# A change to a kernel

A Trainium2 kernel in raw Bass. Each change is traced through the code before it is run; then its result is given, and at the end why.

## The inputs

From the reference program:

~~~python
D_MODEL = 1024
BATCH = 1
SEQ = 256
DEPTH = 2
GRID_W = 64
CTX_LEN = 256
CHUNK = 64
SHORT_CONV = 3
GLA_HEADS = 4
GLA_DK = 128
GLA_DV = 256
GLA_GATE_RANK = 16
GLA_GATE_TAU = 16.0
SSD_HEADS = 16
SSD_HEADDIM = 64
SSD_STATE = 128
SSD_GROUPS = 2
DT_MIN = 0.001
DT_MAX = 0.1
CONF_CH = D_MODEL
CONF_KERNEL = 31
GDN_HEADS = 8
GDN_DK = 128
GDN_DV = 128
N_EXPERTS = 16
EC_CAPACITY = 2
EXPERT_FF = D_MODEL
GLA_QK = GLA_HEADS * GLA_DK
GLA_V = GLA_HEADS * GLA_DV
SSD_INNER = SSD_HEADS * SSD_HEADDIM
SSD_BC = SSD_GROUPS * SSD_STATE
GDN_QK = GDN_HEADS * GDN_DK
GDN_V = GDN_HEADS * GDN_DV
AB_SPLITS = (GLA_QK, GLA_QK, GLA_V, GLA_V, 2 * GLA_GATE_RANK, SSD_INNER, SSD_INNER, SSD_BC, SSD_BC, 2 * SSD_HEADS)
IN_AB = 2 * GLA_QK + 2 * GLA_V + 2 * GLA_GATE_RANK + 2 * SSD_INNER + 2 * SSD_BC + 2 * SSD_HEADS
AB_MIX = GLA_V + SSD_INNER
CD_SPLITS = (CONF_CH, CONF_CH, GDN_QK, GDN_QK, GDN_V, GDN_V, 2 * GDN_HEADS, 2 * GDN_HEADS)
CD_MIX = CONF_CH + GDN_V
~~~

The reference program's inputs, by name, type and shape:

~~~text
x: float32 [1, 256, 1024]
c: float32 [1, 1024]
ctx: float32 [1, 256, 1024]
c_ctx: float32 [1024]
mod_w: float32 [2, 1024, 6144]
mod_b: float32 [2, 6144]
norm1_g: float32 [2, 1024]
norm2_g: float32 [2, 1024]
ab_w_in: float32 [1, 1024, 5696]
ab_b_in: float32 [1, 5696]
ab_w_out: float32 [1, 2048, 1024]
ab_b_out: float32 [1, 1024]
gla_w_gate2: float32 [1, 2, 16, 512]
gla_b_gate2: float32 [1, 2, 512]
gla_norm_g: float32 [1, 1024]
ssd_conv_w: float32 [1, 3, 1536]
ssd_conv_b: float32 [1, 1536]
ssd_dt_bias: float32 [1, 2, 16]
ssd_a_log: float32 [1, 2, 16]
ssd_d: float32 [1, 16]
ssd_norm_g: float32 [1, 1024]
cd_w_in: float32 [1, 1024, 6176]
cd_b_in: float32 [1, 6176]
cd_w_out: float32 [1, 2048, 1024]
cd_b_out: float32 [1, 1024]
conf_dw_w: float32 [1, 31, 1024]
conf_dw_b: float32 [1, 1024]
conf_ln_g: float32 [1, 1024]
conf_ln_b: float32 [1, 1024]
gdn_conv_w: float32 [1, 3, 3072]
gdn_a_log: float32 [1, 2, 8]
gdn_dt_bias: float32 [1, 2, 8]
gdn_norm_g: float32 [1, 1024]
moe_router: float32 [2, 1024, 16]
moe_w1: float32 [2, 16, 1024, 1024]
moe_w3: float32 [2, 16, 1024, 1024]
moe_w2: float32 [2, 16, 1024, 1024]
final_norm_g: float32 [1024]
~~~

## The kernel

This version passes the check below. Parts that the changes do not touch are left out, as marked.

~~~python
from contextlib import ExitStack
import concourse.bass as bass
from concourse import mybir
ALU = mybir.AluOpType
ACT = mybir.ActivationFunctionType
F32 = mybir.dt.float32
I32 = mybir.dt.int32
BF16 = mybir.dt.bfloat16
AX = mybir.AxisListType
P = 128
D = 1024
KD = D // P
# ... lines 13 to 18 left out
SH = 16
CK = 31
GW, ROWS = 64, SEQ // 64
PADW = GW + CK - 1
E, CAP = 16, 32
Q = E // 4
TINY = 1e-30
COLS = [("mod_b0", 48), ("mod_b1", 48), ("norm1", 16), ("norm2", 16), ("final", 8), ("cvec", 16),
        ("ab_b", 45), ("ab_bout", 8), ("gla_bg", 8), ("gla_g", 8), ("ssd_cw", 36), ("ssd_cb", 12),
        ("ssd_g", 8), ("ssd_dtb", 1), ("ssd_alog", 1), ("cd_b", 49), ("cd_bout", 8), ("conf_w", 248),
        ("conf_b", 8), ("conf_g", 8), ("conf_bb", 8), ("gdn_cw", 72), ("gdn_g", 8), ("gdn_dtb", 1),
        ("gdn_alog", 1)]
COL_AT = {}
NCOLS = 0
for _name, _width in COLS:
    COL_AT[_name] = NCOLS
    NCOLS += _width
AB_GLA = [("small", 0)] + [("q", i) for i in range(4)] + [("k", i) for i in range(4)] \
    + [("v", i) for i in range(8)] + [("r", i) for i in range(8)]
# ... lines 38 to 43 stand in the diff
    g = mod(0, 0)
    g += [("gla", 8 * i, 1) for i in range(4)]
    g += mod(0, 1)
    g += [("ssd", 8 * i, 1) for i in range(3)]
    g += mod(0, 2)
# ... lines 49 to 56 stand in the diff
RING = 3
MOE_ORDER = [("w1", 0, 0), ("w1", 0, 1), ("w3", 0, 0), ("w3", 0, 1), ("w1", 1, 0), ("w1", 1, 1),
             ("w3", 1, 0), ("w3", 1, 1), ("w2", 0, 0), ("w2", 1, 0), ("w2", 0, 1), ("w2", 1, 1)]
# ... lines 60 to 68 stand in the diff
def hybrid_backbone(nc, A, out):
    rg = Ring()
    with ExitStack() as ctx:
        def sem(name):
            return ctx.enter_context(nc.semaphore(name))
        def sb(name, shape, dt=F32, stack=ctx):
            return stack.enter_context(nc.sbuf_tensor(name, shape, dt))
        bank01 = ctx.enter_context(nc.psum_tensor("bank01", [P, 2, 512], F32))
        bank23 = ctx.enter_context(nc.psum_tensor("bank23", [P, 2, 512], F32))
        ps = [bank01[:, 0, :], bank01[:, 1, :], bank23[:, 0, :], bank23[:, 1, :]] \
            + [ctx.enter_context(nc.psum_tensor(f"bank{i}", [P, 512], F32))[:, :] for i in range(4, 8)]
        ring = sb("ring", [P, RING, 4, 2048])
        x = sb("x", [P, KD, T])
        hT = sb("hT", [P, KD, T])
        cols = sb("cols", [P, NCOLS])
        modT = sb("modT", [P, 2, 12, 4, 2])
        afac = sb("afac", [P, 2, 2, KD, 2])
        ident = sb("ident", [P, P])
        ones = sb("ones", [P, P])
# ... lines 88 to 100 left out
        def mod(layer, part, k, s):
            return modT[:, layer, 2 * part + k // 4, k % 4, s:s + 1]
# ... lines 103 to 162 left out
        with ExitStack() as st:
# ... lines 164 to 190 left out
            def spaces(flat, *shapes):
                got, at = [], 0
                for n, width in shapes:
                    got.append([flat[:, at + width * i:at + width * i + width] for i in range(n)])
                    at += n * width
                return got
            lent = ring[:, rg.first["moe1"] % RING, :, :].rearrange("p j n -> p (j n)")
# ... lines 198 to 210 left out
        landed = [sem(f"landed{i}") for i in range(RING)]
# ... lines 212 to 214 left out
        S = {}
        def sg(name):
            if name not in S:
                S[name] = sem(name)
            return S[name]
        block = ctx.enter_context(nc.Block())
        def prime(eng, name):
            for _ in range(2):
# ... lines 223 to 225 left out
        def load_experts(sp, first, layer):
            with sp.Fori(0, Q) as q:
                for gi in range(len(MOE_ORDER)):
                    s = (first + gi) % RING
                    sp.wait_ge(w_used, 12 * q + first + gi - RING + 1)
                    sp.dma_start(ring[:, s, :, :].rearrange("p j n -> p (j n)"),
                                 A["moe_w"][layer, bass.ds(12 * q + gi, 1)].rearrange("g p n -> p (g n)")).then_inc(landed[s], 16)
        def load_group(sp, n, stage, i):
            s = n % RING
            if stage.startswith("mod"):
                layer, r = int(stage[3]), int(stage[4])
                w = A["mod_w"][layer].rearrange("(k p) n -> p k n", p=P)
                for g in range(4):
                    cb = 4 * r + g
                    sp.dma_start(ring[:, s, g, :].rearrange("p (k n) -> p k n", k=4),
                                 w[:, 4 * i:4 * i + 4, 512 * cb:512 * cb + 512]).then_inc(landed[s], 16)
            elif stage in ("gla", "ssd", "cd"):
                w = A["cd_w"] if stage == "cd" else A["ab_w"]
                base, count = {"gla": (0, 25), "ssd": (25, 20), "cd": (0, 49)}[stage]
                m = min(8, count - i)
                sp.dma_start(ring[:, s, :, :].rearrange("p a (b n) -> p (a b) n", b=2)[:, 0:m, :],
                             w[base + i:base + i + m].rearrange("c p n -> p c n")).then_inc(landed[s], 16)
            elif stage in ("about", "cdout"):
                w = A["ab_wo"] if stage == "about" else A["cd_wo"]
                sp.dma_start(ring[:, s, :, :], w[i:i + 4].rearrange("c p n -> p c n")).then_inc(landed[s], 16)
        GLA_KINDS = {"small": ("plain", False, True), "q": ("plain", False, True), "k": ("plain", False, True),
                     "v": ("plain", True, True), "r": ("silu", False, True)}
        SSD_KINDS = {"z": ("silu", False, True), "xs": ("conv", True, True), "bm": ("conv", True, True),
                     "cm": ("conv", False, True)}
        CD_KINDS = {"small": ("plain", False, True), "gb": ("gate", False, False), "ga": ("glu", False, False),
                    "og": ("silu", False, False), "q": ("conv", True, False), "k": ("conv", True, True), "v": ("conv", True, True)}
        counts = {"tile": 0, "turn": 0, "conv": 0}
        def plan(stage, tiles, kinds, bias, bias0):
# ... lines 259 to 265 stand in the diff
                counts["tile"] += 1
                counts["turn"] += turn
                counts["conv"] += how == "conv"
            return made
        PLAN = {"gla": plan("gla", AB_GLA, GLA_KINDS, "ab_b", 0), "ssd": plan("ssd", AB_SSD, SSD_KINDS, "ab_b", len(AB_GLA)),
                "cd": plan("cd", CD_ALL, CD_KINDS, "cd_b", 0)}
        def conv_pad(p):
            return (cpad2 if p["group"] >= rg.first["cd"] else cpad)[:, p["conv"] % 2]
        def conv_sum(p):
            return (cacc2 if p["group"] >= rg.first["cd"] else cacc)[:, p["conv"] % 2, :]
        def turn_source(p):
            if p["kind"] == "bm":
                return bmc[:, p["i"], :]
            if p["how"] == "conv":
                return conv_sum(p)
            return e1[:, :] if p["turn"] % 2 == 0 else e3[:, :]
        conv_turn = [p["turn"] for made in PLAN.values() for p in made if p["conv"] is not None]
        def heads(ap):
            return ap.rearrange("p (c a b) -> p c a b", a=2, b=64)
        def edge(d):
            return P - 1 if d == 0 else 0
        def used(layer, q, gi):
            return rg.first[f"moe{layer}"] + 12 * q + gi + 1
        def gathered(layer, streams, q, b):
            return 16 * layer + 2 * len(streams) * q + b
        @block.sync
        def _(sp):
            sp.dma_start(cols[:, :], A["cols"]).then_inc(consts_in, 16)
            sp.dma_start(x[:, :, :], A["xT"].rearrange("(k p) t -> p k t", p=P)).then_inc(consts_in, 16)
            for n, (stage, i, dmas) in enumerate(rg.groups):
                if stage in ("moe0", "moe1"):
                    if i == 0:
                        if stage == "moe1":
                            sp.wait_ge(sg("gdn_O"), KD)
                        load_experts(sp, n, int(stage[3]))
                    continue
                if n >= RING:
                    sp.wait_ge(w_used, n - RING + 1)
                load_group(sp, n, stage, i)
            sp.wait_ge(sg("out_ready"), 1)
            sp.dma_start(out.rearrange("(k p) t -> p k t", p=P), hT[:, :, SEQ:T]).then_inc(sg("out_written"), 16)
            sp.wait_ge(sg("out_written"), 16)
        @block.tensor
        def _(pe):
# ... lines 310 to 316 stand in the diff
                else:
                    pe.wait_ge(sg("mod_row_copied"), 3 * layer + r)
                for kh in range(2):
                    group_in(first + kh)
                    w = slot(first + kh).rearrange("p g (k n) -> p g k n", k=4)
                    for k in range(4):
                        for g in range(4):
                            last = mm(ps[6][32 * g:32 * g + 32, :], act_c[:, 4 * kh + k, :], w[:, g, k, :],
                                      start=(kh == 0 and k == 0), stop=(kh == 1 and k == 3),
# ... lines 326 to 331 stand in the diff
                else:
                    pe.wait_ge(sg("mod_added"), 3 * layer + r)
                    if r == 0:
                        pe.wait_ge(sg("norm_ms"), 2)
# ... lines 336 to 341 stand in the diff
                    pe.wait_ge(sg("norm_squares2" if j % 2 else "norm_squares"), 4 * i + j // 2 + 1)
                    last = mm(ps[7][:, 0:cw], ones[:, :], hT[:, k, T - cw:T], start=(j == 0), stop=(j == KD - 1))
                last.then_inc(sg("norm_sums"), 1)
            def gla_gate(n):
                h, d = n // 2, n % 2
                if n == 0:
                    pe.wait_ge(consts_in, 64)
                    pe.wait_ge(sg("proj_evacuated"), 1)
# ... lines 350 to 357 stand in the diff
                            group_in(p["group"])
                        if p["no"] >= 4:
                            pe.wait_ge(sg("proj_evacuated"), p["no"] - 3)
                        w = slot(p["group"]).rearrange("p a (b k c) -> p (a b) k c", b=2, k=KD)[:, p["place"]]
                        for k in range(KD):
                            if j == 0 and ready is not None:
                                pe.wait_ge(sg("h_ready"), ready + k + 1)
                            last = mm(ps[p["no"] % 4][:, p["c0"]:T], w[:, k, :], hT[:, k, p["c0"]:T],
                                      start=(k == 0), stop=(k == KD - 1))
                        last.then_inc(sg("proj_done"), 1)
                        if p["last"]:
                            pe.drain().then_inc(w_used, 1)
                    if gates and j % 3 == 1 and j < 24:
                        gates(j // 3)
                    if j >= lag and made[j - lag]["turn"] is not None:
                        p = made[j - lag]
                        m = p["turn"]
                        pe.wait_ge(sg("turn_ready"), m + 1)
                        if m >= 2:
                            pe.wait_ge(sg("turn_copied"), m - 1)
                        src = turn_source(p)
                        for t in range(p["c0"] // P, NT):
                            last = nc.tensor.transpose(ps[4 + m % 2][:, t * P:(t + 1) * P], src[:, t * P:(t + 1) * P], ident[:, :])
                        last.then_inc(sg("turn_done"), 1)
# ... lines 382 to 430 left out
            def ssd_gates():
                pe.wait_ge(sg("gate_cums"), 1)
                pe.wait_ge(sg("proj_evacuated"), len(PLAN["gla"]) + len(PLAN["ssd"]))
# ... lines 434 to 480 left out
                        with pe.Fori(0, 3) as pair:
                            for hp in range(2):
                                decays(k0 + 2 * pair + 2 + hp, hp)
                            for hp in range(2):
                                outputs(k0 + 2 * pair + hp, hp, lambda t: xs_t[:, bass.ds(pair + 4 * g, 1), t, :])
                        for hp in range(2):
                            outputs(k0 + 6 + hp, hp, lambda t: xs_t[:, 4 * g + 3, t, :])
                pe.wait_ge(sg("ssd_pass"), 4)
                for c in range(8):
                    if c >= 4:
                        pe.wait_ge(sg("ssd_gated"), c - 3)
                    for t in range(NT):
                        last = nc.tensor.transpose(ps[c % 4][:, t * P:(t + 1) * P], ysb[:, t, c * P:(c + 1) * P], ident[:, :])
                    last.then_inc(sg("ssd_turned"), 1)
                for g in range(2):
                    pe.wait_ge(sg("ssd_squares"), g + 1)
                    for c in range(4):
                        last = mm(ps[4 + g][:, :], ones[:, :], x[:, c, :], start=(c == 0), stop=(c == 3))
                    last.then_inc(sg("ssd_sums"), 1)
# ... lines 500 to 505 stand in the diff
            def gdn():
                tiles = [slice(t * P, (t + 1) * P) for t in range(NT)]
                half = [slice(0, 64), slice(64, 128)]
                W, O = ps[6], ps[7]
                def order(i, d):
                    return (1, 0, 3, 2)[i] if d else i
                def level_r(p, l):
                    if not 0 <= p < KD:
                        return
                    pe.wait_ge(sg("gdn_H"), 6 * p + l)
                    H, S = Hb[l % 3], ES[p % 2]
                    for d in range(2):
                        for t in range(NT):
                            if l < 6:
                                for hf in ((0, 1), (1, 0))[d]:
                                    r = half[hf]
                                    last = mm(U4[r, d ^ hf, t, :], S[r, d, t, r], H[r, d ^ hf, t, :], start=True, stop=True,
                                              skip_group_check=True, tile_position=(64 * hf, 64 * hf))
                            else:
# ... lines 525 to 628 left out
                def state_out(s, i):
# ... lines 630 to 632 left out
                    for d in range(2):
                        at = T * d + order(i, d) * P
                        last = mm(W[:, P * d:P * d + P], kcs[s % 3][:, at:at + P], Sg[d], start=True, stop=True, skip_group_check=True)
# ... lines 636 to 702 left out
            def out_projection_cd():
                first = rg.first["cdout"]
                def chunk(c, k0):
                    if c % 4 == 0 and k0 == 0:
                        group_in(first + c // 4)
                    w = slot(first + c // 4)[:, c % 4, :].rearrange("p (k c) -> p k c", k=16)
# ... lines 709 to 733 left out
            def out_projection(stage, layer, mixed, c0):
                for c in range(8):
                    n = rg.first[stage] + c // 4
# ... lines 737 to 747 left out
            def route(layer, streams):
# ... lines 749 to 755 left out
                for i, t in enumerate(tiles):
# ... lines 757 to 774 left out
                for i, s in enumerate(streams):
# ... lines 776 to 781 left out
            def experts(layer, streams):
                first = rg.first[f"moe{layer}"]
# ... lines 784 to 798 left out
                def product(q, gi, kh, lhs, banks):
                    s = (first + gi) % RING
                    pe.wait_ge(landed[s], q * 64 + rg.landed[first + gi])
# ... lines 802 to 809 left out
                def turn(q, hf, bank):
# ... lines 811 to 831 left out
                for q in range(Q):
# ... lines 833 to 849 left out
                    turn(q, 0, 5)
# ... lines 851 to 857 left out
                    turn(q, 1, 0)
# ... lines 859 to 864 left out
            pe.wait_ge(consts_made, 1)
            norm(0, T)
            modulation(0, 0)
            project(PLAN["gla"], gates=gla_gate, ready=0)
            pe.wait_ge(sg("gla_zeroed"), 1)
            gla()
            pe.wait_ge(sg("head_mixed"), GH)
            modulation(0, 1)
            project(PLAN["ssd"])
            ssd_gates()
            modulation(0, 2)
            ssd()
            pe.wait_ge(sg("ssd_mixed"), 2)
            out_projection("about", 0, lambda k: (mixA if k < 8 else zmix)[:, k % 8, :], 0)
            norm(1, T)
            modulation(1, 0)
            pe.wait_ge(sg("h_ready"), 2 * KD)
            route(0, (0, 1))
            pe.wait_ge(sg("routed"), 1)
# ... lines 884 to 893 stand in the diff
            pe.wait_ge(sg("h_ready"), 4 * KD)
            route(1, (1,))
            pe.wait_ge(sg("routed"), 2)
            experts(1, (1,))
            norm(4, SEQ)
        @block.scalar
        def _(act):
            A_ = nc.scalar.activation
            def conditioning():
                act.wait_ge(sg("cond_zeroed"), 1)
                A_(act_c[:, :, 0:2], col("cvec", 0, 16).rearrange("p (s k) -> p k s", s=2), ACT.Silu).then_inc(sg("cond_ready"), 1)
            def modulation(layer, r):
                act.wait_ge(sg("mod_rows"), 3 * layer + r + 1)
                if 3 * layer + r:
                    act.wait_ge(sg("mod_turned"), 3 * layer + r)
                act.drain()
                A_(mrow[:, :], ps[6][:, :], ACT.Copy).then_inc(sg("mod_row_copied"), 1)
            def norm(i, layer, which, cw):
                if i == 0:
# ... lines 913 to 919 left out
                if i == 0:
                    modulation(0, 0)
                if layer is None:
                    return
                act.wait_ge(sg("afac_ready"), 2 * layer + which + 1)
                for k in range(KD):
                    act.wait_ge(sg("norm_scaled"), 8 * i + k + 1)
                    for s in range(2):
# ... lines 928 to 930 left out
                        last = A_(hT[:, k, cc], hT[:, k, cc], ACT.Identity, bias=mod(layer, 3 * which, k, s),
# ... lines 932 to 944 left out
            def project(made, dest, conv_bias=None, gates=False, between=None):
                def kq_squares(p):
                    act.wait_ge(sg("turn_copied"), p["turn"] + 1)
                    first, v = (0, k_t) if p["kind"] == "k" else (4, q_t)
                    act.drain()
                    for t in range(NT if first == 0 else 2):
                        A_(mrow[:, t * P:t * P + P], v[:, p["i"], t, :], ACT.Square, accum_out=rkq[:, p["i"], first + t:first + t + 1])
                def finish_conv(p):
                    c = p["conv"]
                    act.wait_ge(sg("conv_done"), c + 1)
                    to = conv_sum(p)[:, p["c0"]:T] if dest(p) is None else dest(p)
                    A_(to, conv_sum(p)[:, p["c0"]:T], ACT.Silu, bias=conv_bias(p)).then_inc(sg("conv_silu"), 1)
                    if p["turn"] is not None:
                        act.drain().then_inc(sg("turn_ready"), 1)
                waiting = None
                for j, p in enumerate(made):
                    bank, c0 = ps[p["no"] % 4], p["c0"]
                    act.wait_ge(sg("proj_done"), p["no"] + 1)
                    if p["how"] == "conv":
# ... lines 964 to 967 left out
                        if p["group"] >= rg.first["cd"]:
# ... lines 969 to 972 left out
                    elif p["how"] in ("gate", "glu"):
# ... lines 974 to 976 left out
                        A_(gsig[i % 2] if p["how"] == "gate" else gval[i % 2], bank[:, SEQ:T],
                           ACT.Sigmoid if p["how"] == "gate" else ACT.Identity, bias=p["bias"]).then_inc(sg("proj_evacuated"), 1)
                        if p["how"] == "glu":
                            act.drain().then_inc(sg("glu_in"), 1)
                    elif p["turn"] is not None:
                        if p["turn"] >= 2:
                            act.wait_ge(sg("turn_done"), p["turn"] - 1)
                        A_(turn_source(p), bank[:, :], ACT.Identity, bias=p["bias"]).then_inc(sg("proj_evacuated"), 1)
                        act.drain().then_inc(sg("turn_ready"), 1)
                    else:
                        A_(dest(p), bank[:, c0:T], ACT.Silu if p["how"] == "silu" else ACT.Identity,
                           bias=p["bias"]).then_inc(sg("proj_evacuated"), 1)
                    if gates and j % 3 == 1:
                        gla_logits(j // 3)
                    if gates and j % 3 == 2:
                        gla_softplus(j // 3)
                    if waiting is not None:
                        finish_conv(waiting)
                    waiting = p if p["how"] == "conv" else None
                    if j >= 4 and made[j - 4]["kind"] in ("k", "q") and made[j - 4]["turn"] is not None:
                        kq_squares(made[j - 4])
                    if between is not None:
                        between(j)
                if waiting is not None:
                    finish_conv(waiting)
                for p in made[-4:]:
# ... lines 1003 to 1008 stand in the diff
                if j == 3:
                    A_(small[64:128, :], small[64:128, :], ACT.Sqrt)
                if j == 6:
                    act.wait_ge(sg("sp_abs"), 2)
                    A_(alogx[0:64, :], cols[0:64, COL_AT["gdn_alog"]:COL_AT["gdn_alog"] + 1], ACT.Exp)
                    A_(g_u[0:64, :], g_u[0:64, :], ACT.Exp, scale=-1.0).then_inc(sg("sp_u"), 1)
                if j == 12:
                    act.wait_ge(sg("sp_w"), 2)
                    A_(g_l[0:64, :], g_w[0:64, :], ACT.Ln).then_inc(sg("sp_ln"), 1)
            def gdn_gates():
# ... lines 1019 to 1030 stand in the diff
                        return
                    if n >= 2:
                        act.wait_ge(sg("gdn_Yd"), n - 1)
                    one = id64[:, :].unsqueeze(1).unsqueeze(1).broadcast_to([P, 2, NT, 64])
                    A_(Hb[1], one, ACT.Copy)
                    A_(Fb[n % 2], one, ACT.Copy).then_inc(sg("gdn_Ip"), 1)
                def level(p, l):
                    if not 0 <= p < KD:
                        return
                    act.wait_ge(sg("gdn_R"), 6 * p + l)
                    A_(Rs, U4, ACT.Copy).then_inc(sg("gdn_Rs"), 1)
                def far_blocks(p):
                    if not 0 <= p < KD:
                        return
                    act.wait_ge(sg("gdn_P"), 6 * p + 6)
                    if p > 0:
                        act.wait_ge(sg("gdn_V"), 4 * p)
                    A_(Yt[0:64, 0, :, 64:128], P4[0:64, 0, :, :], ACT.Copy)
                    A_(Yt[64:128, 1, :, 0:64], P4[64:128, 1, :, :], ACT.Copy).then_inc(sg("gdn_Y6"), 1)
                def decay(n, d):
# ... lines 1051 to 1120 left out
            def out_projection(layer, streams):
                act.wait_ge(sg("out_bias"), layer + 1)
                for c in range(8):
# ... lines 1124 to 1126 left out
                    for s in streams:
                        cc = slice(s * SEQ, (s + 1) * SEQ)
                        last = A_(hT[:, c % 2, cc], ps[c % 4][:, cc], ACT.Identity, bias=gbias[:, c, s:s + 1], scale=mod(layer, 2, c, s))
# ... lines 1130 to 1188 left out
            def ssd_gates():
# ... lines 1190 to 1193 left out
                modulation(0, 2)
# ... lines 1195 to 1249 left out
            def dest(p):
                if p["kind"] == "small":
                    return small[:, :]
                if p["kind"] == "og":
                    return og[:, p["i"], :]
                if p["how"] == "conv" and (p["kind"] == "xs" or p["group"] >= rg.first["cd"]):
                    return None
                return {"q": g_q, "k": g_k, "r": mixA, "z": zmix, "bm": bmc, "cm": cmc}[p["kind"]][:, p["i"], :]
            def ssd_conv_bias(p):
                return col("ssd_cb", {"xs": 0, "bm": 8, "cm": 10}[p["kind"]] + p["i"])
# ... lines 1260 to 1264 left out
            project(PLAN["gla"], dest, gates=True)
            gla()
            modulation(0, 1)
            act.wait_ge(sg("conv_pads"), 1)
            project(PLAN["ssd"], dest, ssd_conv_bias, between=ssd_softplus)
# ... lines 1270 to 1277 left out
            modulation(1, 0)
# ... lines 1279 to 1282 left out
            project(PLAN["cd"], dest, lambda p: 0.0, between=gate_softplus)
# ... lines 1284 to 1293 left out
        def _(dve):
            V = nc.vector
            def modulation(layer, r):
                dve.wait_ge(sg("mod_turned"), 3 * layer + r + 1)
                src = ps[7][:, :].rearrange("p (q g s) -> p g q s", q=4, g=4)[:, :, :, 0:2]
                bias = col(f"mod_b{layer}", 16 * r, 16).rearrange("p (g q) -> p g q", g=4).unsqueeze(3).broadcast_to([P, 4, 4, 2])
                V.tensor_tensor(modT[:, layer, 4 * r:4 * r + 4, :, :], src, bias, ALU.add)
                dve.drain().then_inc(sg("mod_added"), 1)
                if r != 1:
                    w = r // 2
                    sc = modT[:, layer, 6 * w + 2:6 * w + 4, :, :].rearrange("p a b s -> p (a b) s")
                    g = col("norm1" if w == 0 else "norm2", 8 * layer, 8).unsqueeze(2).broadcast_to([P, KD, 2])
                    V.scalar_tensor_tensor(afac[:, layer, w, :, :], sc, 1.0, g, ALU.add, ALU.mult).then_inc(sg("afac_ready"), 1)
# ... lines 1307 to 1331 left out
            def project(made, dest, taps=None, gates=False, between=None):
# ... lines 1333 to 1340 left out
                glu_at = {j + n: (p["i"], lo, hi) for j, p in enumerate(made) if p["how"] == "glu" for n, (lo, hi) in enumerate(CONF_STEPS)}
                for j in range(len(made) + 2):
                    if j < len(made) and made[j]["how"] == "glu":
                        i = made[j]["i"]
# ... lines 1345 to 1348 left out
                    if j < len(made) and made[j]["how"] == "conv":
                        p = made[j]
                        c, s0 = p["conv"], p["c0"] // SEQ
                        if p["kind"] == "k" and p["i"] == 0 and p["group"] >= rg.first["cd"]:
# ... lines 1353 to 1358 left out
                        if c >= 2:
                            dve.wait_ge(sg("conv_silu"), c - 1)
                            before = conv_turn[c - 2]
                            if before is not None:
                                dve.wait_ge(sg("turn_done"), before + 1)
                        to = conv_sum(p)[:, p["c0"]:T].rearrange("p (s t) -> p s t", t=SEQ)
                        w, pad = taps(p), conv_pad(p)
                        V.tensor_scalar(to, pad[:, s0:2, 1:SEQ + 1], w[1], None, ALU.mult)
                        dve.drain()
                        V.scalar_tensor_tensor(to, pad[:, s0:2, 0:SEQ], w[0], to, ALU.mult, ALU.add)
                        dve.drain()
                        V.scalar_tensor_tensor(to, pad[:, s0:2, 2:SEQ + 2], w[2], to, ALU.mult, ALU.add).then_inc(sg("conv_done"), 1)
                    if j >= 2 and made[j - 2]["turn"] is not None:
                        p = made[j - 2]
                        dve.wait_ge(sg("turn_done"), p["turn"] + 1)
                        V.tensor_copy(dest(p), ps[4 + p["turn"] % 2][:, p["c0"]:T].rearrange("p (t c) -> p t c", c=P)).then_inc(sg("turn_copied"), 1)
                    if gates and 1 <= j < 24 and j % 3 == 1:
                        gla_magnitude(j // 3)
                    if gates and j >= 3 and j % 3 == 0:
                        gla_sums(j // 3 - 1)
                    if j in glu_at:
                        conformer_taps(*glu_at[j])
                    if between is not None:
# ... lines 1382 to 1387 stand in the diff
                    dve.drain()
                    V.scalar_tensor_tensor(g_u[rows], g_z[rows], -1.0, g_z[rows], ALU.mult, ALU.max).then_inc(sg("sp_abs"), 1)
                if j == 8:
                    softplus_head(rows, g_u, g_w, g_sp)
                if j == 14:
                    softplus_end(rows, g_z, g_u, g_l, g_sp)
                    V.tensor_scalar(small[rows, :], g_sp[rows], alogx[rows, :], -1.0, ALU.mult, ALU.mult)
                if j == 16:
                    dve.drain()
                    V.tensor_tensor_scan(gcb[0:32, :], rst128[0:32, :], small[0:32, :], 0.0, ALU.mult, ALU.add)
                    V.tensor_tensor_scan(gcb[32:64, ::-1], rst128[32:64, :], small[32:64, ::-1], 0.0, ALU.mult, ALU.add)
                if j == 20:
                    dve.wait_ge(sg("cd_consts"), 2)
                    V.memset(albuf2, 0.0)
                    dve.drain()
                    for t in range(NT):
                        for d in range(2):
                            e = t * P + edge(d)
                            last = V.tensor_scalar(albuf2[0:64, t, 32 * d:32 * d + 32], ident[0:64, 32 * d:32 * d + 32], gcb[0:64, e:e + 1], None, ALU.mult)
                    last.then_inc(sg("gate_cums"), 1)
            def gdn_gates():
                dve.drain().then_inc(sg("conf_ready"), 1)
                dve.wait_ge(sg("kq_squared"), 1)
                V.tensor_scalar(rkq[:, :, :], rkq[:, :, :], 1e-6, None, ALU.add).then_inc(sg("root_in"), 1)
                dve.wait_ge(sg("gate_cums_turned"), 2)
                tm = ps[0].rearrange("p (t d r) -> p t d r", t=NT, d=4)
                V.tensor_copy(gcT, tm[:, :, 0:2, 0:8])
                V.tensor_scalar(ngcT, tm[:, :, 0:2, 0:8], -1.0, None, ALU.mult)
                V.tensor_copy(sT, tm[:, :, 2:4, 0:8])
                V.tensor_copy(egl2, ps[1][:, 0:256].rearrange("p (t d r) -> p t d r", t=NT, d=2)[:, :, :, 0:8])
                dve.drain()
                V.tensor_tensor(ekd, egl2, gcT, ALU.subtract).then_inc(sg("gate_gap"), 1)
                dve.wait_ge(sg("root_out"), 4)
                V.reciprocal(rkq[:, :, :], rkq[:, :, :])
                dve.drain()
                V.tensor_scalar(rkq[:, :, 4:6], rkq[:, :, 4:6], float(P) ** -0.5, None, ALU.mult)
                rk = rkq[:, :, 0:NT].rearrange("p h t -> p t h").unsqueeze(2).broadcast_to([P, NT, 2, 8])
# ... lines 1425 to 1432 stand in the diff
                half = [slice(0, 64), slice(64, 128)]
                def order(i, d):
                    return (1, 0, 3, 2)[i] if d else i
                def keys(n):
                    if n >= KD:
                        return
                    if n >= 3:
                        dve.wait_ge(sg("gdn_K"), 3 * (n - 2))
                    V.tensor_tensor(K1t[n % 3].rearrange("p (t c) -> p t c", c=P), k_t[:, n, :, :],
                                    skT[:, :, 1, n:n + 1].broadcast_to([P, NT, P]), ALU.mult)
                    V.tensor_tensor(k_t[:, n, :, :], k_t[:, n, :, :],
                                    skT[:, :, 0, n:n + 1].broadcast_to([P, NT, P]), ALU.mult).then_inc(sg("gdn_Kt"), 1)
                def queries(n):
                    if n >= KD:
                        return
                    V.tensor_tensor(q_t[:, n, :, :], q_t[:, n, :, :], rkq[:, n, 4:6].unsqueeze(2).broadcast_to([P, 2, P]),
                                    ALU.mult).then_inc(sg("gdn_Kt"), 1)
                def level(p, l):
                    if not 0 <= p < KD:
# ... lines 1452 to 1600 left out
            def route(layer, streams):
# ... lines 1602 to 1651 left out
                for i, s in enumerate(streams):
# ... lines 1653 to 1656 left out
            def experts(layer, streams):
# ... lines 1658 to 1663 left out
                def add(q, steps):
                    if q < 0:
                        return
                    for dt in steps:
                        dve.wait_ge(sg("moe_sum"), 8 * (Q * layer + q) + dt + 1)
                        for s in streams:
                            cc = slice(s * SEQ, (s + 1) * SEQ)
                            last = V.scalar_tensor_tensor(x[:, dt, cc], ps[(4, 7)[dt % 2]][:, cc], mod(layer, 5, dt, s),
# ... lines 1672 to 1696 left out
            def ssd_gates():
# ... lines 1698 to 1726 left out
                modulation(0, 2)
# ... lines 1728 to 1865 left out
            def dest(p):
                if p["group"] >= rg.first["cd"]:
                    return {"v": v_t, "q": q_t, "k": k_t}[p["kind"]][:, p["i"], :, :]
                return {"v": g_v, "xs": xs_t, "bm": bm_t}[p["kind"]][:, p["i"], :, :]
            def cd_taps(p):
                return [col("gdn_cw", 24 * w + 8 * "qkv".index(p["kind"]) + p["i"]) for w in range(3)]
            def ssd_taps(p):
                return [col("ssd_cw", 12 * w + {"xs": 0, "bm": 8, "cm": 10}[p["kind"]] + p["i"]) for w in range(3)]
# ... lines 1874 to 1876 left out
            modulation(0, 0)
            project(PLAN["gla"], dest, gates=True)
            gla()
            modulation(0, 1)
# ... lines 1881 to 1883 left out
            project(PLAN["ssd"], dest, ssd_taps)
# ... lines 1885 to 1888 left out
            modulation(1, 0)
# ... lines 1890 to 1893 left out
            project(PLAN["cd"], dest, cd_taps, between=gate_softplus)
# ... lines 1895 to 1902 left out
        def _(pool):
# ... lines 1904 to 1945 left out
            def gdn_masks():
                at = gts[:, :, :, :, :].rearrange("p i t d h -> p (i t d h)")
                blk, near, prev, m = at[:, 0:P], at[:, P:P + 64], at[:, P + 64:P + 128], at[:, P + 128:P + 192]
# ... lines 1949 to 1960 left out
                for l in range(6):
# ... lines 1962 to 1976 left out
                            cut = [v.rearrange("p (n o c) -> p n o c", o=2, c=b)[:, :, odd, :] for v in (to, near, trim[:, 1 - odd, :])]
                            G.tensor_tensor(cut[0], cut[1], cut[2], ALU.mult)
                    else:
                        for odd, r in enumerate((slice(0, 64), slice(64, 128))):
                            G.tensor_tensor(to[r, :], near[r, :], trim[r, 1 - odd, :], ALU.mult)
                            pool.drain()
                    pool.drain()
                    G.tensor_copy(prev, near)
                    G.tensor_copy(fmask[:, l, :], m)
                    pool.drain()
                    G.tensor_tensor(m, m, to, ALU.mult)
                    pool.drain()
                    G.tensor_copy(hmask[:, l, :], m)
                    pool.drain()
            def gdn():
                pool.wait_ge(sg("x_ready"), 2)
                G.memset(gluR[:, :, :, :], 0.0)
                pool.drain().then_inc(sg("cd_consts"), 1)
                gdn_masks()
# ... lines 1996 to 2002 stand in the diff
                pool.drain()
                def before_level(p, l):
                    if not 0 <= p < KD:
                        return
                    pool.wait_ge(sg("gdn_F"), 6 * p + l)
                    G.tensor_tensor(Hb[(l + 1) % 3], Fb[p % 2], pmask[:, l - 1, :].unsqueeze(1).unsqueeze(1).broadcast_to([P, 2, NT, 64]),
                                    ALU.mult).then_inc(sg("gdn_Hp"), 1)
                def values(p, d):
                    if not 0 <= p < KD:
                        return
                    if d == 1 and p >= 2:
                        pool.wait_ge(sg("gdn_rhs"), 3 * (p - 1))
                    to = v1t[p % 2].rearrange("p (t c) -> p t c", c=P) if d else v_t[:, p, :, :]
                    last = G.tensor_tensor(to, v_t[:, p, :, :], sT[:, :, d, p:p + 1].broadcast_to([P, NT, P]), ALU.mult)
                    if d == 0:
                        last.then_inc(sg("gdn_vt"), 1)
                def masked_decay(n):
                    if n >= KD:
                        return
# ... lines 2022 to 2032 left out
                def near_blocks(p):
# ... lines 2034 to 2039 left out
                    for hf, r in enumerate((slice(0, 64), slice(64, 128))):
# ... lines 2041 to 2057 left out
def pack_columns(np, a):
    got = np.zeros((P, NCOLS), np.float32)
    def put(name, vec, at=0):
        v = np.asarray(vec).reshape(-1, P).T
        got[:, COL_AT[name] + at:COL_AT[name] + at + v.shape[1]] = v
    def tiles(vec, order, place):
        for j, (kind, i) in enumerate(order):
            if kind != "small":
                o = place[kind] + i * P
# ... lines 2067 to 2107 left out
def pack_projection(np, w, order, place, gates):
    got = np.zeros((len(order), P, KD, P), np.float32)
    for j, (kind, i) in enumerate(order):
        if kind == "small":
            for dst, src, n in gates:
                got[j, :, :, dst:dst + n] = w[:, src:src + n].reshape(KD, P, n).transpose(1, 0, 2)
        else:
            o = place[kind] + i * P
# ... lines 2116 to 2119 left out
def pack_experts(np, a):
    got = np.empty((2, 4, len(MOE_ORDER), P, 4, 4, 512), np.float32)
    for gi, (name, half, kh) in enumerate(MOE_ORDER):
# ... lines 2123 to 2142 left out
def kernel(**inputs):
# ... lines 2144 to 2149 left out
    for name, a in lay_out(np, {k: np.asarray(v) for k, v in inputs.items()}).items():
        arrays[f"in_{name}"] = a
        args[name] = nc.dram_tensor(f"in_{name}", a.shape, _mybir.dt.from_np(a.dtype), kind="ExternalInput").ap()
    out = nc.dram_tensor("out_t", (D, SEQ), F32, kind="ExternalOutput").ap()
# ... lines 2154 to 2156 left out
~~~

## The check

Each version is built for the chip and then run in the instruction-level simulator with its race detector on. The run must end, and the outputs must be finite and agree with the reference within bounds. A version can fail by a data race, a semaphore race, a deadlock, NaN or inf, wrong values, a read of memory that it has not written, or a refusal by the build. The simulator fills memory that was never written with NaN and refuses most reads of bytes that still belong to an earlier tile.

## Change 1, to the kernel above

~~~diff
--- before.py
+++ after.py
@@ -38,6 +38,7 @@
 AB_SSD = [("xs", i) for i in range(8)] + [("bm", 0), ("bm", 1), ("cm", 0), ("cm", 1)] + [("z", i) for i in range(8)]
 CD_ALL = [("small", 0)] + [(k, i) for i in range(8) for k in ("gb", "ga", "k", "v", "og", "q")]
 CONF_STEPS = [(0, 7), (7, 13), (13, 19), (19, 25), (25, 31)]
+CD_MODS = {3: 1, 4: 2}
 def weight_groups():
     def mod(layer, r):
         return [(f"mod{layer}{r}", i, 4) for i in range(2)]
@@ -49,8 +50,10 @@
     g += [("about", 4 * i, 1) for i in range(2)]
     g += mod(1, 0)
     g += [("moe0", i, 1) for i in range(12 * Q)]
-    g += [("cd", 8 * i, 1) for i in range(7)]
-    g += mod(1, 1) + mod(1, 2)
+    for i in range(7):
+        if i in CD_MODS:
+            g += mod(1, CD_MODS[i])
+        g += [("cd", 8 * i, 1)]
     g += [("cdout", 4 * i, 1) for i in range(2)]
     g += [("moe1", i, 1) for i in range(12 * Q)]
     return g
@@ -60,9 +63,10 @@
 class Ring:
     def __init__(self):
         self.groups = weight_groups()
-        self.first, self.landed = {}, []
+        self.first, self.at, self.landed = {}, {}, []
         total = [0] * RING
-        for n, (stage, _, dmas) in enumerate(self.groups):
+        for n, (stage, i, dmas) in enumerate(self.groups):
+            self.at[stage, i] = n
             self.first.setdefault(stage, n)
             total[n % RING] += 16 * dmas
             self.landed.append(total[n % RING])
@@ -259,7 +263,7 @@
             made = []
             for j, (kind, i) in enumerate(tiles):
                 how, turn, both = kinds[kind]
-                made.append(dict(group=rg.first[stage] + j // 8, place=j % 8, kind=kind, i=i, how=how,
+                made.append(dict(group=rg.at[stage, j - j % 8], place=j % 8, kind=kind, i=i, how=how,
                                  no=counts["tile"], last=j % 8 == 7 or j == len(tiles) - 1,
                                  turn=counts["turn"] if turn else None, conv=counts["conv"] if how == "conv" else None,
                                  c0=0 if both else SEQ, bias=col(bias, bias0 + j)))
@@ -310,7 +314,7 @@
             mm = nc.tensor.matmul
             def group_in(n):
                 pe.wait_ge(landed[n % RING], rg.landed[n])
-            def modulation(layer, r):
+            def modulation_rows(layer, r):
                 first = rg.first[f"mod{layer}{r}"]
                 if layer == 0 and r == 0:
                     pe.wait_ge(sg("cond_ready"), 1)
@@ -326,6 +330,7 @@
                                       tile_position=(0, 32 * g))
                     last.then_inc(w_used, 1)
                 pe.drain().then_inc(sg("mod_rows"), 1)
+            def modulation_turn(layer, r):
                 pe.wait_ge(sg("mod_row_copied"), 3 * layer + r + 1)
                 if layer == 0 and r == 0:
                     pe.wait_ge(sg("norm_ms"), 1)
@@ -336,6 +341,14 @@
                 for q in range(4):
                     nc.tensor.transpose(ps[7][:, q * P:(q + 1) * P], mrow[:, q * P:(q + 1) * P], ident[:, :])
                 pe.drain().then_inc(sg("mod_turned"), 1)
+            def modulation(layer, r):
+                modulation_rows(layer, r)
+                modulation_turn(layer, r)
+            def modulation_between(j):
+                if j % 8 == 0 and j // 8 in CD_MODS:
+                    modulation_rows(1, CD_MODS[j // 8])
+                if j % 8 == 1 and j // 8 in CD_MODS:
+                    modulation_turn(1, CD_MODS[j // 8])
             def norm(i, cw):
                 for j in range(KD):
                     k = j // 2 + (KD // 2 if j % 2 else 0)
@@ -350,8 +363,10 @@
                 if n >= 2:
                     pe.wait_ge(sg("gla_z"), n - 1)
                 mm(ps[6 + n % 2][:, :], w2p[:, 4 * d + h, :], small[:, :], start=True, stop=True).then_inc(sg("gla_gz"), 1)
-            def project(made, lag=2, gates=None, ready=None):
+            def project(made, lag=2, gates=None, ready=None, between=None):
                 for j in range(len(made) + lag):
+                    if between is not None:
+                        between(j)
                     if j < len(made):
                         p = made[j]
                         if p["place"] == 0:
@@ -500,6 +515,7 @@
             def gdn_gates():
                 pe.wait_ge(sg("gate_cums"), 2)
                 pe.wait_ge(sg("proj_evacuated"), sum(len(made) for made in PLAN.values()))
+                pe.wait_ge(sg("turn_copied"), counts["turn"])
                 for t in range(NT):
                     nc.tensor.transpose(ps[0][:, t * P:(t + 1) * P], gcb[:, t * P:(t + 1) * P], ident[:, :])
                 mm(ps[1][:, 0:256], ones[:, :], albuf2, start=True, stop=True).then_inc(sg("gate_cums_turned"), 1)
@@ -884,10 +900,8 @@
             experts(0, (0, 1))
             pe.wait_ge(sg("x_ready"), 2)
             norm(2, T)
-            project(PLAN["cd"], ready=2 * KD)
-            modulation(1, 1)
+            project(PLAN["cd"], ready=2 * KD, between=modulation_between)
             gdn_gates()
-            modulation(1, 2)
             gdn()
             out_projection_cd()
             norm(3, SEQ)
@@ -1003,6 +1017,10 @@
                     if p["kind"] in ("k", "q") and p["turn"] is not None:
                         kq_squares(p)
             def gate_softplus(j):
+                if j % 8 == 7 and j // 8 + 1 in CD_MODS:
+                    modulation(1, CD_MODS[j // 8 + 1])
+                if j % 8 == 0 and j // 8 in CD_MODS:
+                    act.wait_ge(sg("mod_turned"), 3 + CD_MODS[j // 8] + 1)
                 if j == 1:
                     act.drain()
                     A_(small[64:128, :], small[64:128, :], ACT.Sigmoid)
@@ -1019,12 +1037,10 @@
                 act.drain().then_inc(sg("kq_squared"), 1)
                 act.wait_ge(sg("root_in"), 4)
                 A_(rkq[:, :, :], rkq[:, :, :], ACT.Sqrt).then_inc(sg("root_out"), 1)
-                modulation(1, 1)
                 act.wait_ge(sg("gate_gap"), 2)
                 A_(egl2, egl2, ACT.Exp)
                 A_(negc, gcT, ACT.Exp)
                 A_(ekd, ekd, ACT.Exp).then_inc(sg("gate_exps"), 1)
-                modulation(1, 2)
             def gdn():
                 def cleared(n):
                     if n >= KD:
@@ -1382,6 +1398,8 @@
                         between(j)
             def gate_softplus(j):
                 rows = slice(0, 64)
+                if j % 8 == 2 and j // 8 in CD_MODS:
+                    modulation(1, CD_MODS[j // 8])
                 if j == 2:
                     dve.wait_ge(sg("proj_evacuated"), PLAN["cd"][0]["no"] + 1)
                     V.tensor_scalar(g_z[rows], small[rows, :], cols[rows, COL_AT["gdn_dtb"]:COL_AT["gdn_dtb"] + 1], None, ALU.add)
@@ -1425,8 +1443,6 @@
                 V.tensor_tensor(skT, sT, rk, ALU.mult)
                 dve.wait_ge(sg("gate_exps"), 2)
                 V.tensor_scalar(negc, negc, -1.0, None, ALU.mult)
-                modulation(1, 1)
-                modulation(1, 2)
                 dve.drain()
             def gdn():
                 tiles = [slice(t * P, (t + 1) * P) for t in range(NT)]
@@ -1996,7 +2012,6 @@
                 pool.drain().then_inc(sg("cd_consts"), 1)
                 pool.wait_ge(sg("gate_gap"), 2)
                 pool.wait_ge(sg("gate_exps"), 2)
-                pool.wait_ge(sg("mod_rows"), 6)
                 G.memset(Yt[0:64, 1, :, 64:128], 0.0)
                 pool.drain()
                 G.memset(Yt[64:128, 0, :, 0:64], 0.0)
~~~

### Trace

1. The diff, hunk by hunk.
   - `CD_MODS = {3: 1, 4: 2}`; `weight_groups` puts mod11 before cd group 3 and mod12 before cd group 4. This touches ring slots and the `landed` totals.
   - `Ring` gains `self.at`, and `plan` looks its group up there.
   - PE `modulation` splits into rows (ps[6], `mod_rows`) and turn (mrow to ps[7], `mod_turned`); `modulation_between(j)` is new, and `project` calls it first in each trip.
   - PE `gdn_gates` gains a wait on `turn_copied`; the two later modulations go.
   - ACT and DVE modulations move from `gdn_gates` into `gate_softplus`.
   - Pool loses `pool.wait_ge(sg("mod_rows"), 6)` before the `Yt` memsets.

2. Group order against consumption. The list is cd 0, 8, 16, mod11 twice, cd 24, mod12 twice, cd 32, 40, 48, cdout. PE trips j=0..23 consume the first three groups, `between(24)` takes mod11, tile 24 opens cd 24, `between(32)` takes mod12, and tile 32 opens cd 32. The orders are equal, so `sp.wait_ge(w_used, n - RING + 1)` still counts the same groups. `landed` totals are recomputed in the loop, and a slot refills only after its use, so no later group's DMA can fill an earlier count.

3. Does `rg.at[stage, j - j % 8]` always exist? Stage gla has 25 tiles and keys 0, 8, 16, 24; ssd has 20 and keys 0, 8, 16; cd has 49 and keys 0 to 48. All were written with those `i`. The cd group number is still at least `rg.first["cd"]`, so the conv buffer choice is unchanged.

4. Which slot is lent? `lent` is slot `rg.first["moe1"] % RING`, whose last user before moe1 sits three groups earlier. That was mod12's second half and is now cd group 48. Dropping the `mod_rows` wait is therefore dangerous only if `Yt` could be cleared before tile 48's matmuls end. Pool still waits `gate_gap` 2. DVE raises it after `gate_cums_turned` 2, which PE raises after all of `project` and after `proj_evacuated` for every tile. The new last reader is covered by that chain. The placement of `Yt` is left out, but the chain holds either way.

5. Banks 6 and 7 during the cd projection. Projections use `ps[p["no"] % 4]` and turns use `ps[4 + m % 2]`, so 6 and 7 are not theirs. `norm(2)` summed into ps[7]; tile 0 waits `h_ready` 2·KD+k+1, so the scaled hT exists and those sums have been consumed well before j=24. The experts' banks lie behind `x_ready` 2. No projection accumulation is open when `between` runs, since each tile closes with `stop`.

6. Does ACT's scratch use of mrow clobber the row? `kq_squares` writes `mrow[:, t * P:t * P + P]`. ACT fills mrow at the end of j=23 and waits for `mod_turned` 5 only at the end of j=24. Trip 24 would square `made[20]`. CD_ALL index 20 gives (20-1)%6=1, which is "ga", so there is no square. For the second row, j=32 would square `made[28]`, (27)%6=3, which is "v", again none. Trip 25 squares `made[21]`, a "k", but after the wait. The earlier squares at j=22 (`made[18]`, q) and j=31 (`made[27]`, k) precede the copy, and `modulation` has `act.drain()` before it. The gap is exactly clear of writers.

7. Cycle at j=23/24? ACT in trip 23 runs `finish_conv(made[22])` and then `between`, waiting `mod_rows` 5. PE needs trip 23 done: tile 23 waits evacuation of tile 19; the transposes of `made[21]` need `turn_ready`, raised by ACT in trip 22. So PE reaches `between(24)`, which waits `mod_row_copied` 4, already met, and raises `mod_rows` 5. PE trip 24 needs tile 20 evacuated and `turn_ready` for `made[22]`, raised before ACT blocked. ACT meanwhile copies the row (`mod_turned` 4 is old). PE `between(25)` gets `mod_row_copied` 5 and `mod_added` 4, and raises `mod_turned` 5. ACT trip 24 needs `proj_done` of tile 24 before its wait. It proceeds.

8. The second round: ACT trip 31 finishes `made[30]` (q) before blocking on `mod_rows` 6. PE trip 31 transposes `made[29]`, an "og", so nothing. `between(32)` runs, and trip 32 transposes `made[30]`, whose `turn_ready` exists. `between(33)` needs `mod_added` 5, from DVE trip 26. DVE trip 26 needs `mod_turned` 5 from PE trip 25, and no PE step up to 25 needs DVE beyond about trip 23. DVE trip 34 waits `mod_turned` 6 from PE trip 33. ACT trips 24 and 32 need no DVE work past 31. No cycle appears; the left-out gate and glu waits use the two-deep buffers and cannot be read in full.

9. DVE reads of ps[7] against GDN's `O = ps[7]`. PE `gdn_gates` now has `pe.wait_ge(sg("turn_copied"), counts["turn"])`. The last turned tile is 48 (q), copied in DVE trip 50, long after trip 34, whose `mod_added` sits on a drain. Every turned tile gets one copy in trips up to len+1, so the count is reachable. This wait also covers the last reads of banks 4 and 5. ACT's ps[6] read is ordered by `mod_row_copied` before PE's second turn.

10. What did the removed modulations order in `gdn_gates`? PE used to wait `mod_row_copied` 6, which followed ACT's `gate_gap` 2, hence DVE's reads of ps[0] and ps[1]. PE now enters `gdn()` directly after `gate_cums_turned`. If its first matmul hit bank 0 or 1 without its own wait, it would race with DVE's reads of that bank, such as `V.tensor_copy(gcT, ...)` for bank 0. The printed users wait on `gdn_H`, and key scaling signals `gdn_Kt` from DVE's `gdn`, after its `gate_exps` 2. A first product over the scaled `k_t` must follow that signal, but the opening lines of PE `gdn` are left out, so this stays a residual doubt.

11. ACT and DVE lose their mod waits too. DVE still waits `gate_exps` 2 and drains; ACT still waits `gate_gap` 2 before its exponentials. Both follow PE's last cd matmul, so their writes into ring or hT space are safe.

12. modT and afac. r=1 writes parts 2 and 3, r=2 parts 4 and 5 of layer 1; the norm(2) reads use parts 0 and 1. `afac_ready` reaches 4 in the same order, earlier. `mod_b1` columns and act_c were available already. Operands keep their shapes and engines, so legality does not change.

13. Weighing. No certain fault is found. The riskiest new access is ACT's mrow between copy and transpose, closed by `act.wait_ge(sg("mod_turned"), 3 + CD_MODS[j // 8] + 1)` together with the tile kinds at 20 and 28. The remaining risk is a bank race at the unseen start of PE's `gdn`. The forecast is a pass.

Verdict before the run: it passes the check (chance of passing: 82 in 100).

### Result

The version passed the check. It also gave the right result on a Trainium2 chip.

## Why change 1 passed

A near version failed with a data race:

~~~text
PsumBankConflict: PSUM bank conflict (core 0): PE WRITE(bank4) and the earlier DVE READ(bank4) both use PSUM bank 4, partitions 0-31, and nothing orders them: the earlier instruction is DVE instruction #1025 and engine PE is only synchronized with DVE instructions through #1024.
Prior Instruction I-12175 : DVE TensorCopy wait:S[turn_done]>=41 out=[dt.float32@v_t_set+3584:[[4096, 128], [1, 512]]] in=[dt.float32@bank4_set:[[512, 128], [1, 512]]]  update:S[turn_copied]++1
[cut]
~~~

From that version to this one:

~~~diff
--- before.py
+++ after.py
@@ -516,4 +516,5 @@
                 pe.wait_ge(sg("gate_cums"), 2)
                 pe.wait_ge(sg("proj_evacuated"), sum(len(made) for made in PLAN.values()))
+                pe.wait_ge(sg("turn_copied"), counts["turn"])
                 for t in range(NT):
                     nc.tensor.transpose(ps[0][:, t * P:(t + 1) * P], gcb[:, t * P:(t + 1) * P], ident[:, :])
~~~

The break that the near version shows is in PSUM bank 4, at the hand-over from projection to GDN. Turned tiles number 42: 8 `v`, 8 `xs` and 2 `bm`, then 24 of `k`, `v`, `q`. Before the last transpose (m = 41), PE waits only for `turn_copied` 40, so the DVE copies of m = 40 (bank 4) and m = 41 (bank 5) may still be unfinished.

Before the change, PE's modulations after the projection ordered this. `mod_row_copied` 5 came from ACT after `root_in` 4, which DVE raises after its project loop; `mod_added` 5 came from DVE's `gdn_gates`. Moved into the projection, these waits stand at PE trips 25 and 33, before the copies of m = 40 and 41 in DVE trips 48 and 50.

The line that replaces them is `pe.wait_ge(sg("turn_copied"), counts["turn"])`, that is 42. The near version differs in that line alone. Its message names a DVE TensorCopy waiting `turn_done` >= 41 and writing `v_t_set+3584`, which is 7 × 512: m = 40, the last `v` tile. #1024 is likely the `conv_done` instruction of the last `q`, issued just before that copy and known to PE through `turn_ready`. The PE writer is cut; likely it is a left-out GDN matmul. The rule, from the message and the PSUM page: two engines on one bank and quadrant need an order.

The trace in hindsight. The forecast was right. Step 9 decided it: it quotes the `turn_copied` wait, shows it reachable and says it covers the last reads of banks 4 and 5. Step 10 asked what the removed modulations had ordered but named only the reads of banks 0 and 1; it did not name the `root_in` and `mod_added` order behind the bank 4 copy. Step 13 ranked mrow as the riskiest access, while the near run points to bank 4. Step 10 rested on left-out opening lines of PE `gdn`, and step 8 on left-out gate and glu waits; the pass shows no race and no hang there in the simulated run, without showing which line orders them.

To carry over. When a block moved out of the gap between two phases carried cross-engine waits, list the last PSUM reads of the earlier phase that only those waits ordered, and check that something still orders them, such as a wait for the full copy count, before the next phase writes those banks.
